# Hybrid layer: FFN, state-space and differential-attention mixer, second FFN

A Trainium2 kernel in Tile, and a series of changes to it. Each change is traced through the code, then its result is given.

The kernel normalises the activations, runs a gated FFN, a mixer that joins a state-space branch with differential attention, and a second FFN, for 256 rows of width 1024. Weights arrive in chunks through three `raw` buffers; ACT and DVE split each chunk into high and low halves in four `k4` tiles, and the PE sums three products per pair into `pj` PSUM tiles, or in `mm_n` into `bg` tiles. State-space and attention steps are generators that `Background.run` advances by estimated cost between the large products; their matmuls write `bg` PSUM tiles. All semaphores are generated from the recorded reads and writes, and `own_order(PE)` fixes the PE's order from the mixer's gate products into the second FFN. The tag `k4` has 29 slots, `pj` 3 and `bg` 5.

## The inputs

The reference program's inputs, by name, type and shape:

~~~text
x: float32 [1, 256, 1024]
ffn1_pre_g: float32 [1, 1024]
ffn1_w_gate: float32 [1, 1024, 2816]
ffn1_w_up: float32 [1, 1024, 2816]
ffn1_w_down: float32 [1, 2816, 1024]
ffn1_post_g: float32 [1, 1024]
mix_pre_g: float32 [1, 1024]
w_in: float32 [1, 1024, 10272]
gate_b: float32 [1, 2048]
ssd_conv_w: float32 [1, 4, 3072]
ssd_conv_b: float32 [1, 3072]
ssd_dt_bias: float32 [1, 32]
ssd_A_log: float32 [1, 32]
ssd_D: float32 [1, 32]
ssd_norm_g: float32 [1, 2048]
ssd_w_branch: float32 [1, 2048, 1024]
da_lambda_q1: float32 [1, 64]
da_lambda_k1: float32 [1, 64]
da_lambda_q2: float32 [1, 64]
da_lambda_k2: float32 [1, 64]
da_subln_g: float32 [1, 128]
da_w_branch: float32 [1, 1024, 1024]
w_out: float32 [1, 1024, 1024]
mix_post_g: float32 [1, 1024]
ffn2_pre_g: float32 [1, 1024]
ffn2_w_gate: float32 [1, 1024, 2816]
ffn2_w_up: float32 [1, 1024, 2816]
ffn2_w_down: float32 [1, 2816, 1024]
ffn2_post_g: float32 [1, 1024]
~~~

## The kernel

This version passes the check below.

~~~python
from contextlib import ExitStack
import concourse.bass as bass
import concourse.tile as tile
from concourse import mybir
from concourse._compat import with_exitstack
F32 = mybir.dt.float32
F32R = mybir.dt.float32r
AF = mybir.ActivationFunctionType
ALU = mybir.AluOpType
AX = mybir.AxisListType
SILU = "silu_and_others"
EXP_LN = "natural_log_exp_and_others"
SIGMOID = "sigmoid_and_others"
P = 128
T = 256
D = 1024
FF = 2816
KD = D // P
EPS = 1e-6
H_SSD = 32
H_ATT = 8
NEG = -1e30
K4_BUFS = 29
K3_BUFS = 3
K2_BUFS = 7
RAW_BUFS = 3
AHEAD = 3
WARM = 6
FILL = 8
TAIL = 3
BG_US = 2.8
@with_exitstack
def tile_hybrid_layer(ctx: ExitStack, tc: tile.TileContext, x, ffn1_pre_g, ffn1_w_gate, ffn1_w_up,
                      ffn1_w_down, ffn1_post_g, mix_pre_g, w_in, gate_b, ssd_conv_w, ssd_conv_b,
                      ssd_dt_bias, ssd_A_log, ssd_D, ssd_norm_g, ssd_w_branch, da_lambda_q1,
                      da_lambda_k1, da_lambda_q2, da_lambda_k2, da_subln_g, da_w_branch, w_out,
                      mix_post_g, ffn2_pre_g, ffn2_w_gate, ffn2_w_up, ffn2_w_down, ffn2_post_g, out):
    nc = tc.nc
    const = ctx.enter_context(tc.tile_pool(name="const", bufs=1))
    sb = ctx.enter_context(tc.tile_pool(name="sb", bufs=1))
    ps = ctx.enter_context(tc.tile_pool(name="ps", bufs=1, space=bass.MemoryType.PSUM))
    dram = ctx.enter_context(tc.tile_pool(name="dram", bufs=1, space=bass.MemoryType.DRAM))
    def k4(shape, name, dt=F32):
        return sb.tile(shape, dt, tag="k4", name=name, bufs=K4_BUFS)
    def k3(shape, name, dt=F32):
        return sb.tile(shape, dt, tag="k3", name=name, bufs=K3_BUFS)
    def k2(shape, name, dt=F32):
        return sb.tile(shape, dt, tag="k2", name=name, bufs=K2_BUFS)
    def jk(shape, name):
        return sb.tile(shape, F32, tag="jk", name=name, bufs=2)
    def tiny(n, name):
        return sb.tile([P, n], F32, tag=f"tiny{n}", name=name, bufs=10)
    def pj(name):
        return ps.tile([P, 512], F32, tag="pj", name=name, bufs=3)
    def pjt(name):
        return pj(name).rearrange("p (m t) -> p m t", m=2)
    def bg(shape, name):
        return ps.tile(shape, F32, tag="bg", name=name, bufs=5)
    chunks = []
    def t_chunk(w, k0, c0):
        chunks.append((w[k0:k0 + D, c0:c0 + T].rearrange("(j p) c -> p j c", p=P), [P, KD, T]))
    def s_chunk(w, k0, c0):
        chunks.append((w[k0:k0 + 512, c0:c0 + 512].rearrange("(j p) c -> p j c", p=P), [P, 4, 512]))
    def n_chunk(w, k0):
        chunks.append((w[k0:k0 + 2 * P, :].rearrange("(j p) c -> p j c", p=P), [P, 2, D]))
    w_in2 = w_in[0]
    Z0, XS0, B0, C0, DT0, Q0, KK0, V0, G0 = 0, 2048, 4096, 4608, 5120, 5152, 6176, 7200, 8224
    def ffn_chunks(wg, wu, wd):
        for w in (wg, wu):
            for k0 in (0, 512):
                s_chunk(w[0], k0, 0)
        for j in range(2, FF // T):
            t_chunk(wg[0], 0, j * T)
            t_chunk(wu[0], 0, j * T)
        for j in range(FF // T):
            n_chunk(wd[0], j * T)
    ffn_chunks(ffn1_w_gate, ffn1_w_up, ffn1_w_down)
    for c in range(2):
        for k0 in (0, 512):
            s_chunk(w_in2, k0, V0 + c * 512)
    for c in range(4):
        t_chunk(w_in2, 0, B0 + c * T)
    for c in range(8):
        t_chunk(w_in2, 0, XS0 + c * T)
    for c in range(8):
        t_chunk(w_in2, 0, Z0 + c * T)
    for c in range(4):
        t_chunk(w_in2, 0, Q0 + c * T)
        t_chunk(w_in2, 0, KK0 + c * T)
    for c in range(8):
        t_chunk(w_in2, 0, G0 + c * T)
    for c in range(4):
        t_chunk(ssd_w_branch[0], 0, c * T)
        t_chunk(ssd_w_branch[0], D, c * T)
    for c in range(4):
        t_chunk(da_w_branch[0], 0, c * T)
    for c in range(4):
        n_chunk(w_out[0], c * 2 * P)
    ffn_chunks(ffn2_w_gate, ffn2_w_up, ffn2_w_down)
    raws, splits = [], []
    taken = [0]
    def load_to(n):
        while len(raws) < min(n, len(chunks)):
            i = len(raws)
            src, shape = chunks[i]
            r = sb.tile(shape, F32, tag="raw", name=f"raw{i}", bufs=RAW_BUFS)
            nj = shape[1] // 4 if i == 0 else shape[1] // 2 if i < 4 else shape[1]
            for j in range(0, shape[1], nj):
                nc.sync.dma_start(r[:, j:j + nj, :], src[:, j:j + nj, :])
            raws.append(r)
    def split_steps(ahead=True):
        i = len(splits)
        load_to(i + 1)
        r, shape = raws[i], chunks[i][1]
        nj = shape[1] // 2
        his, los = [], []
        splits.append((his, los))
        for q in range(2):
            hi = k4([P, nj, shape[2]], f"whi{i}{q}", F32R)
            lo = k4([P, nj, shape[2]], f"wlo{i}{q}", F32R)
            his.append(hi)
            los.append(lo)
            n = 1 if i == 0 else nj
            for j in range(0, nj, n):
                js = slice(j, j + n)
                nc.scalar.copy(hi[:, js, :], r[:, q * nj + j:q * nj + j + n, :])
                nc.vector.tensor_sub(lo[:, js, :], r[:, q * nj + j:q * nj + j + n, :], hi[:, js, :].bitcast(F32))
                yield
        raws[i] = None
        if ahead:
            load_to(i + 1 + RAW_BUFS)
    def split_to(n):
        while len(splits) < min(n, len(chunks)):
            for _ in split_steps():
                pass
    def take(ahead=AHEAD):
        i = taken[0]
        taken[0] += 1
        split_to(i + ahead)
        his, los = splits[i]
        splits[i] = None
        nj = chunks[i][1][1] // 2
        return (lambda j: his[j // nj][:, j % nj, :], lambda j: los[j // nj][:, j % nj, :])
    def split(hi, lo, src):
        nc.scalar.copy(hi, src)
        nc.vector.tensor_sub(lo, src, hi.bitcast(F32))
    def mm_t(acc, w, act, k0=0, first=True, last=True, slot=None):
        (wh, wl), (ah, al, _) = w, act
        acc = acc if isinstance(acc, list) else [acc[:, m, :] for m in range(2)]
        for m in range(2):
            cs = slice(m * P, (m + 1) * P)
            for j in range(KD):
                nc.tensor.matmul(acc[m], wh(j)[:, cs], ah(k0 + j), start=first and j == 0, stop=False)
                nc.tensor.matmul(acc[m], wh(j)[:, cs], al(k0 + j), start=False, stop=False)
            for j in range(KD):
                nc.tensor.matmul(acc[m], wl(j)[:, cs], ah(k0 + j), start=False,
                                 stop=last and j == KD - 1)
            if slot and m == 0:
                slot()
    def mm_w(dst, name, w, act):
        (wh, wl), (ah, _, ahl) = w, act
        for m in range(2):
            acc = pj(f"{name}{m}")
            cs = slice(m * P, (m + 1) * P)
            for j in range(KD):
                if j:
                    nc.tensor.matmul(acc[:, :T], wl(j)[:, cs], ah(j), start=False, stop=False)
                nc.tensor.matmul(acc, wh(j)[:, cs], ahl(j), start=j == 0, stop=j == KD - 1)
                if not j:
                    nc.tensor.matmul(acc[:, :T], wl(j)[:, cs], ah(j), start=False, stop=False)
            nc.scalar.copy(dst[:, m, :], acc[:, T:])
            nc.vector.tensor_tensor(dst[:, m, :], acc[:, :T], dst[:, m, :], ALU.add)
    def mm_nat(acc, w, act, k0, first, last, late):
        (wh, wl), (ah, al) = w, act
        pairs = [(ah, wh), (al, wh), (ah, wl)] if late == "w" else [(ah, wh), (ah, wl), (al, wh)]
        terms = [(p, j) for j in range(4) for p in pairs[:2]] if late == "w" else \
            [(p, j) for p in pairs[:2] for j in range(4)]
        terms += [(pairs[2], j) for j in range(4)]
        for i, ((a, b), j) in enumerate(terms):
            nc.tensor.matmul(acc, a(k0 + j), b(j), start=first and i == 0, stop=last and i == 11)
    act_since, act_fence = [], [None]
    order = mybir.DependencyInfo(mybir.DependencyClass.NoSync, mybir.DependencyReason.DATA)
    def act_table(name):
        f = nc.scalar.preload_act_table_set(name)
        for prev in act_since:
            tc.add_manual_dep(f.ins, prev, order, reason="activation table")
        act_since.clear()
        act_fence[0] = f.ins.name
    def act(*args, **kw):
        a = nc.scalar.activation(*args, **kw)
        if act_fence[0] is not None:
            tc.add_manual_dep(a.ins, act_fence[0], order, reason="activation table")
        act_since.append(a.ins.name)
    order_of, ordered = [ExitStack()], [False]
    def own_order(*engines):
        if not ordered[0]:
            order_of[0].enter_context(tc.manual_schedule(engines=set(engines)))
            ordered[0] = True
    def free_order():
        order_of[0].close()
        ordered[0] = False
    PE, ACT, DVE, SP = (e.engine for e in (nc.tensor, nc.scalar, nc.vector, nc.sync))
    own_order(PE, ACT, DVE, SP)
    stage_a = const.tile([P, P], F32, name="stage_a")
    stage_b = const.tile([P, P], F32, name="stage_b")
    stage_f = const.tile([KD, P], F32, name="stage_f")
    nc.scalar.dma_start(stage_f, ffn1_pre_g[0].rearrange("(c p) -> c p", p=P))
    h = const.tile([P, 2, D], F32, name="h")
    xv = x[0].rearrange("(b p) d -> p b d", p=P)
    halves = (slice(0, 512), slice(512, D))
    for b in range(2):
        for q in range(2):
            nc.sync.dma_start(h[:, b, halves[q]], xv[:, b, halves[q]])
    load_to(RAW_BUFS)
    act_table(SILU)
    ident = const.tile([P, P], F32, name="ident")
    nc.gpsimd.memset(ident, 1.0)
    nc.gpsimd.affine_select(out=ident, in_=ident, compare_op=ALU.is_equal, fill=0.0, base=0,
                            pattern=[[-1, P]], channel_multiplier=1)
    eps_c = const.tile([P, 1], F32, name="eps_c")
    nc.gpsimd.memset(eps_c, EPS)
    nhalf = const.tile([P, 1], F32, name="nhalf")
    nc.gpsimd.memset(nhalf, -0.5)
    ones = const.tile([P, P], F32, name="ones")
    nc.gpsimd.memset(ones, 1.0)
    pw = bg([P, P], "warm")
    def warm(n):
        for i in range(n):
            nc.tensor.matmul(pw, ident, ident, start=True, stop=True)
    warm(WARM)
    cols_f = const.tile([P, KD], F32, name="cols_f")
    pt = bg([P, KD], "pt_cols_f")
    nc.tensor.transpose(pt, stage_f, ident[:KD, :KD])
    nc.vector.tensor_copy(cols_f, pt)
    cols_a = const.tile([P, P], F32, name="cols_a")
    col, gain_rows = {}, []
    row = 0
    for name, v in (("mx", mix_pre_g), ("f2", ffn2_pre_g), ("gb", gate_b),
                    ("ng", ssd_norm_g), ("cb", ssd_conv_b), ("sg", da_subln_g)):
        n = v.shape[1] // P
        gain_rows.append((row, n, v))
        col[name] = row
        row += n
    n_a = row
    uT = [None] * 2
    def new_u(tag):
        for i in range(2):
            uT[i] = sb.tile([P, 4, 2, T], F32R, tag="u8", name=f"u{i}_{tag}", bufs=2)
    act_u = (lambda j: uT[j // 4][:, j % 4, 0, :], lambda j: uT[j // 4][:, j % 4, 1, :],
             lambda j: uT[j // 4][:, j % 4, :, :])
    uh, ul, _ = act_u
    def sum_sq(ss, src, fold, name):
        junk = jk([P, 512], name)
        nc.scalar.activation(junk, src, AF.Square, scale=(fold / D) ** 0.5, accum_out=ss)
    def rstd_of(ss, fold, name):
        r = tiny(1, name)
        nc.gpsimd.tensor_scalar(r, ss[:, 0:1], ss[:, 1:2], fold * EPS, ALU.add, ALU.add)
        f = nc.gpsimd.tensor_tensor(r, r, nhalf, ALU.pow)
        last_pool[0] = f.ins
        return r
    last_pool = [None]
    def turn(b, q, src, g, to, name):
        pu = bg([P, 4, P], f"pu_{name}{b}{q}")
        for i in range(4):
            nc.tensor.transpose(pu[:, i, :], src[:, i * P:(i + 1) * P], ident)
        hi, lo = to(q)
        for i in range(4):
            nc.scalar.activation(hi[:, i, :], pu[:, i, :], AF.Identity, scale=g(q * 4 + i))
        for i in range(4):
            nc.vector.scalar_tensor_tensor(lo[:, i, :], pu[:, i, :], g(q * 4 + i), hi[:, i, :].bitcast(F32),
                                           ALU.mult, ALU.subtract)
        return pu
    def in_u(b):
        bs = slice(b * P, (b + 1) * P)
        return lambda q: (uT[q][:, :, 0, bs], uT[q][:, :, 1, bs])
    def of_block(to):
        parts = [to(q) for q in range(2)]
        return lambda j: parts[j // 4][0][:, j % 4, :], lambda j: parts[j // 4][1][:, j % 4, :]
    def rms(b, tag, eng=None):
        ss = tiny(2, f"ss_{tag}{b}")
        for q in range(2):
            src = h[:, b, halves[q]]
            if eng is nc.vector:
                nc.vector.scalar_tensor_tensor(jk([P, 512], f"sq_{tag}{b}{q}"), src, 1.0 / D, src, ALU.mult,
                                               ALU.mult, accum_out=ss[:, q:q + 1])
            else:
                sum_sq(ss[:, q:q + 1], src, 1.0, f"sq_{tag}{b}{q}")
        return rstd_of(ss, 1.0, f"r_{tag}{b}")
    def unit(b, q, r, tag, eng):
        un = k2([P, 512], f"un_{tag}{b}{q}")
        eng.tensor_scalar(un, h[:, b, halves[q]], r, None, ALU.mult)
        return un
    def diag(r, tag):
        dr = k2([P, P], f"dr_{tag}")
        last_pool[0] = nc.gpsimd.tensor_scalar(dr, ident, r, None, ALU.mult).ins
        return dr
    def rescaled(pus, r, g, tag, dr):
        dr = diag(r, tag) if dr is None else dr
        rb = bg([P, P], f"rb_{tag}")
        nc.tensor.matmul(rb, ones, dr, start=True, stop=True)
        rbs = k2([P, P], f"rbs_{tag}")
        nc.scalar.copy(rbs, rb)
        out = []
        for q in range(2):
            us = k2([P, 4, P], f"us_{tag}{q}")
            for i in range(4):
                nc.vector.scalar_tensor_tensor(us[:, i, :], pus[q][:, i, :], g(q * 4 + i), rbs, ALU.mult,
                                               ALU.mult)
            out.append(us)
        return out
    def set_u(us):
        for q in range(2):
            split(*in_u(0)(q), us[q])
    def post_norm(b, acc, pg, fold, tag):
        ss = tiny(2, f"sp_{tag}{b}")
        og = []
        for q in range(2):
            sum_sq(ss[:, q:q + 1], acc[q], fold, f"jp_{tag}{b}{q}")
            og.append(k2([P, 512], f"og_{tag}{b}{q}"))
            nc.vector.tensor_tensor(og[q], acc[q], pg[:, halves[q]], ALU.mult)
        r = rstd_of(ss, fold, f"rp_{tag}{b}")
        for q in range(2):
            hq = h[:, b, halves[q]]
            nc.vector.scalar_tensor_tensor(hq, og[q], r, hq, ALU.mult, ALU.add)
    def load_gain(v, name):
        pg = k4([P, D], name)
        nc.gpsimd.dma_start(pg, v[0].partition_broadcast(P))
        return pg
    def mm_n(acc, acts, ready, turned):
        n = len(acts) // 2
        held = []
        def one(i, w, parts):
            wh, wl = w
            for kt in range(2):
                ah, al = acts[2 * i + kt]
                for b, qs in parts:
                    ts = slice(b * P, (b + 1) * P)
                    for x_, w_ in ((ah, wh), (al, wh), (ah, wl)):
                        for q in qs:
                            nc.tensor.matmul(acc[b][q], x_[:, ts], w_(kt)[:, halves[q]],
                                             start=i == 0 and kt == 0 and x_ is ah and w_ is wh,
                                             stop=i == n - 1 and kt == 1 and w_ is wl)
        for i in range(n):
            w = take()
            if i < n - TAIL:
                one(i, w, ((0, (0, 1)), (1, (0, 1))))
            else:
                held.append((i, w))
        own_order(PE)
        for q in range(2):
            for i, w in held:
                one(i, w, ((0, (q,)),))
        ready(0)
        for q in range(2):
            for i, w in held:
                if q == 1 and i == n - TAIL:
                    turned()
                one(i, w, ((1, (q,)),))
        split_to(taken[0] + AHEAD)
        ready(1)
    class Norm:
        def __init__(self, tag, g):
            self.tag, self.g, self.pus = tag, g, []
            new_u(tag)
            self.to0 = in_u(0)
            self.dr = None
            self.left = []
        def block0(self):
            for q in range(2):
                self.turn0(q)
            self.r0 = rms(0, self.tag)
        def turn0(self, q):
            self.pus.append(turn(0, q, h[:, 0, halves[q]], self.g, self.to0, self.tag))
        def unit1(self, engs=(nc.vector, nc.vector)):
            r = rms(1, self.tag)
            self.un = [unit(1, q, r, self.tag, engs[q]) for q in range(2)]
        def turn1(self, q):
            turn(1, q, self.un[q], self.g, in_u(1), self.tag)
        def products(self, ws, evict, at, turns=((0, 0), (0, 1), (1, 0), (1, 1)), late="u"):
            n = 0
            for b, i in turns:
                act = of_block(self.to0 if b == 0 else in_u(1))
                acc = pj(f"pn_{self.tag}{b}{i}")
                for c in range(2):
                    mm_nat(acc, ws[2 * i + c], act, c * 4, c == 0, c == 1, late if b == 0 else "u")
                    n += 1
                    for f in at.get(n, ()):
                        f()
                if b == 1:
                    evict(b, i, acc, None)
                else:
                    self.left.append(lambda i=i, acc=acc: evict(0, i, acc, self.r0))
            free_order()
        def turns1(self):
            for q in range(2):
                self.turn1(q)
        def settle(self):
            for f in self.left:
                f()
            self.left.clear()
        def rescale(self):
            set_u(rescaled(self.pus, self.r0, self.g, self.tag, self.dr))
    def ffn(post_v, tag, norm, ready, turned, then, at, ws=None, **kw):
        gu = []
        gh = k4([P, 4, T], f"gh_{tag}0", F32R)
        gl = k4([P, 4, T], f"gl_{tag}0", F32R)
        gu += [(gh[:, m, :], gl[:, m, :]) for m in range(4)]
        sgs = []
        def evict(b, i, acc, r):
            if i == 0:
                sgs.append(k2([P, 512], f"sg_{tag}b{b}"))
                act(sgs[b], acc, AF.Silu, scale=1.0 if r is None else r)
            elif r is None:
                nc.vector.tensor_tensor(sgs[b], acc, sgs[b], ALU.mult)
            else:
                nc.vector.scalar_tensor_tensor(sgs[b], acc, r, sgs[b], ALU.mult, ALU.mult)
        def back(b):
            bs = slice(b * P, (b + 1) * P)
            pt_ = bg([P, 4, P], f"pt_{tag}{b}")
            for m in range(4):
                nc.tensor.transpose(pt_[:, m, :], sgs[b][:, m * P:(m + 1) * P], ident)
            split(gh[:, :, bs], gl[:, :, bs], pt_)
        norm.products(ws or [take(1) for _ in range(4)], evict,
                      {n: [f if f else lambda: back(0) for f in fs] for n, fs in at.items()}, **kw)
        back(1)
        del sgs
        then()
        for j in range(2, FF // T):
            if j % 2 == 0:
                gh = k4([P, 4, T], f"gh_{tag}{j}", F32R)
                gl = k4([P, 4, T], f"gl_{tag}{j}", F32R)
            o = (j % 2) * 2
            gu += [(gh[:, o + m, :], gl[:, o + m, :]) for m in range(2)]
            sg = k2([P, 2, T], f"sg_{tag}{j}")
            mm_w(sg, f"pg_{tag}{j}", take(), act_u)
            act(sg, sg, AF.Silu)
            su = k2([P, 2, T], f"su_{tag}{j}")
            mm_w(su, f"pup_{tag}{j}", take(), act_u)
            nc.vector.tensor_tensor(sg, su, sg, ALU.mult)
            split(gh[:, o:o + 2, :], gl[:, o:o + 2, :], sg)
        pg = load_gain(post_v, f"pg_{tag}")
        acc = [[bg([P, 512], f"acc_{tag}{b}{q}") for q in range(2)] for b in range(2)]
        def done(b):
            post_norm(b, acc[b], pg, 4.0, tag)
            ready(b)
        mm_n(acc, gu, done, turned)
    norm = Norm("f1", lambda j: cols_f[:, j:j + 1])
    raw_u = [k4([P, 4, 2, P], f"raw_u{q}", F32R) for q in range(2)]
    norm.to0 = lambda q: (raw_u[q][:, :, 0, :], raw_u[q][:, :, 1, :])
    norm.r0 = rms(0, "f1")
    r1 = rms(1, "f1", nc.vector)
    norm.un = [unit(1, q, r1, "f1", nc.gpsimd) for q in range(2)]
    norm.dr = diag(norm.r0, "f1")
    norm.turn0(0)
    for _ in split_steps(False):
        pass
    norm.turn0(1)
    warm(FILL)
    load_to(1 + RAW_BUFS)
    def gains():
        after_start.append(last_pool[0])
        with tc.issue_after(after_start[0]):
            for row, n, v in gain_rows:
                nc.gpsimd.dma_start(stage_a[row:row + n, :], v[0].rearrange("(c p) -> c p", p=P))
        pt = bg([P, P], "pt_cols")
        nc.tensor.transpose(pt[:, :n_a], stage_a[:n_a, :], ident[:n_a, :n_a])
        nc.vector.tensor_copy(cols_a[:, :n_a], pt[:, :n_a])
    after_start = []
    def next_norm(tag, name):
        g = lambda j: cols_a[:, col[name] + j:col[name] + j + 1]
        made = []
        def ready(b):
            if b == 0:
                made.append(Norm(tag, g))
            else:
                made[0].unit1()
        return made, ready, lambda: made[0].block0()
    ws = [take(1) for _ in range(2)]
    more = lambda: ws.append(take(1))
    made, ready, turned = next_norm("mx", "mx")
    ffn(ffn1_post_g, "f1", norm, ready, turned, gains,
        {1: [norm.turns1], 2: [more], 4: [norm.settle, more], 5: [norm.rescale], 7: [norm.settle, None]}, ws,
        turns=((0, 0), (1, 0), (0, 1), (1, 1)), late="w")
    norm = made[0]
    late = tc.issue_after(after_start[0])
    late.__enter__()
    nc.gpsimd.dma_start(stage_b[:96, :], ssd_conv_w[0].rearrange("k (c p) -> (k c) p", p=P))
    dsk = const.tile([P, 2], F32, name="dsk")
    nc.gpsimd.dma_start(dsk[96:112, :], ssd_D[0].rearrange("(c i) -> c i", i=2))
    nc.gpsimd.tensor_copy(stage_b[96:112, :].rearrange("p (i q) -> p i q", i=2),
                          dsk[96:112, :].unsqueeze(2).to_broadcast([16, 2, 64]))
    cols_b = const.tile([P, 112], F32, name="cols_b")
    pt = bg([P, P], "pt_cols_b")
    nc.tensor.transpose(pt[:, :112], stage_b[:112, :], ident[:112, :112])
    nc.vector.tensor_copy(cols_b, pt[:, :112])
    m3 = const.tile([P, 3, P], F32, name="m3")
    nc.gpsimd.memset(m3, 1.0)
    for i in range(2):
        nc.gpsimd.affine_select(out=m3[:, i, :], in_=m3[:, i, :], compare_op=ALU.is_ge, fill=0.0, base=0,
                                pattern=[[1, P]], channel_multiplier=-1)
    tri = m3[:, 0, :]
    after_m = const.tile([P, P], F32, name="after_m")
    nc.gpsimd.memset(after_m, 1.0)
    nc.gpsimd.affine_select(out=after_m, in_=after_m, compare_op=ALU.is_gt, fill=0.0, base=0,
                            pattern=[[-1, P]], channel_multiplier=1)
    dneg = const.tile([P, 3 * P], F32, name="dneg")
    for o, n, off in ((0, P, 0), (P, T, P)):
        v = dneg[:, o:o + n]
        nc.gpsimd.iota(v, pattern=[[1, n]], base=-off, channel_multiplier=-1,
                       allow_small_or_imprecise_dtypes=True)
        nc.gpsimd.affine_select(out=v, in_=v, compare_op=ALU.is_ge, fill=NEG, base=off,
                                pattern=[[-1, n]], channel_multiplier=1)
    dtb = const.tile([P, H_SSD], F32, name="dtb")
    nc.gpsimd.dma_start(dtb, ssd_dt_bias[0].partition_broadcast(P))
    aexp = const.tile([P, H_SSD], F32, name="aexp")
    nc.gpsimd.dma_start(aexp, ssd_A_log[0].partition_broadcast(P))
    lv = const.tile([P, 4, 64], F32, name="lv")
    for i, v in enumerate((da_lambda_q1, da_lambda_k1, da_lambda_q2, da_lambda_k2)):
        nc.gpsimd.dma_start(lv[:, i, :], v[0].partition_broadcast(P))
    late.__exit__(None, None, None)
    vt = [k4([P, 2, 512], f"v{b}") for b in range(2)]
    def evict_v(b, c, acc, r):
        if r is None:
            nc.scalar.copy(vt[c][:, b, :], acc)
        else:
            nc.scalar.activation(vt[c][:, b, :], acc, AF.Identity, scale=r)
    norm.products([take(1) for _ in range(4)], evict_v,
                  {3: [norm.turns1], 5: [norm.settle, norm.rescale]})
    wdt = k2([P, KD, H_SSD], "wdt")
    nc.gpsimd.dma_start(wdt, w_in2[:, DT0:DT0 + H_SSD].rearrange("(j p) c -> p j c", p=P))
    wdt_h = k2([P, KD, H_SSD], "wdt_h", F32R)
    wdt_l = k2([P, KD, H_SSD], "wdt_l", F32R)
    split(wdt_h, wdt_l, wdt)
    g8 = const.tile([P, 1], F32, name="g8")
    nc.vector.tensor_scalar(g8, cols_a[:, col["sg"]:col["sg"] + 1], 0.8, None, ALU.mult)
    pdt = pj("pdt")[:H_SSD, :T]
    for j in range(KD):
        nc.tensor.matmul(pdt, wdt_h[:, j, :], uh(j), start=j == 0, stop=False)
        nc.tensor.matmul(pdt, wdt_h[:, j, :], ul(j), start=False, stop=False)
        nc.tensor.matmul(pdt, wdt_l[:, j, :], uh(j), start=False, stop=j == KD - 1)
    dtT = k2([H_SSD, T], "dtT")
    nc.scalar.copy(dtT, pdt)
    ptd = bg([P, 2, H_SSD], "ptd")
    for b in range(2):
        nc.tensor.transpose(ptd[:, b, :], dtT[:, b * P:(b + 1) * P], ident[:H_SSD, :H_SSD])
    shp = [P, 2, H_SSD]
    dx = const.tile(shp, F32, name="dx")
    nc.vector.tensor_tensor(dx, ptd, dtb.unsqueeze(1).to_broadcast(shp), ALU.add)
    e = const.tile(shp, F32, name="dte")
    w2 = const.tile(shp, F32, name="dtw2")
    pol = const.tile(shp, F32, name="dtp")
    dt = const.tile(shp, F32, name="dt")
    act_table(EXP_LN)
    lp = const.tile([P, 2, 64], F32, name="lp")
    lvv = lv.rearrange("p (a b) d -> p a b d", b=2)
    tc.keep_in_program_order(nc.vector.tensor_tensor(lp, lvv[:, :, 0, :], lvv[:, :, 1, :], ALU.mult))
    ld = const.tile([P, 2], F32, name="ld")
    nc.vector.tensor_reduce(ld, lp, AX.X, ALU.add)
    act(ld, ld, AF.Exp)
    nlam = const.tile([P, 1], F32, name="nlam")
    nc.vector.tensor_sub(nlam, ld[:, 1:2], ld[:, 0:1])
    nc.vector.tensor_scalar(nlam, nlam, -0.2, None, ALU.add)
    act(aexp, aexp, AF.Exp)
    nc.scalar.activation(e, dx, AF.Abs)
    act(e, e, AF.Exp, scale=-1.0)
    act_table(SILU)
    nc.vector.tensor_scalar(w2, e, 2.0, None, ALU.add)
    nc.vector.reciprocal(w2, w2)
    nc.vector.tensor_tensor(e, e, w2, ALU.mult)
    nc.vector.tensor_tensor(w2, e, e, ALU.mult)
    nc.vector.tensor_scalar(pol, w2, 1.0 / 17, None, ALU.mult)
    for n in (15, 13, 11, 9, 7, 5, 3):
        nc.vector.scalar_tensor_tensor(pol, pol, 1.0 / n, w2, ALU.add, ALU.mult)
    nc.vector.scalar_tensor_tensor(pol, pol, 1.0, e, ALU.add, ALU.mult)
    nc.vector.tensor_scalar(dx, dx, 0.0, None, ALU.max)
    nc.vector.scalar_tensor_tensor(dt, pol, 2.0, dx, ALU.mult, ALU.add)
    av = const.tile(shp, F32, name="av")
    nc.vector.scalar_tensor_tensor(av, dt, -1.0, aexp.unsqueeze(1).to_broadcast(shp), ALU.mult, ALU.mult)
    pac = bg([P, 512], "pac")
    for b in range(2):
        nc.tensor.matmul(pac[:H_SSD, b * P:(b + 1) * P], av[:, b, :], tri, start=True, stop=True)
    nc.tensor.matmul(pac[:, 256:288], tri, av[:, 0, :], start=True, stop=True)
    nc.tensor.matmul(pac[:, 288:320], tri, av[:, 1, :], start=True, stop=True)
    nc.tensor.matmul(pac[:, 320:352], after_m, av[:, 0, :], start=True, stop=True)
    acT = k2([H_SSD, T], "acT")
    nc.scalar.copy(acT, pac[:H_SSD, :T])
    acs = const.tile([P, 3, H_SSD], F32, name="acs")
    nc.scalar.copy(acs, pac[:, 256:352].rearrange("p (a h) -> p a h", a=3))
    acd = dram.tile([H_SSD, T], F32, name="acd")
    nc.gpsimd.dma_start(acd, acT)
    cw = lambda k, c: cols_b[:, k * 24 + c:k * 24 + c + 1]
    def conv(acc, c0, dst):
        for m in range(2):
            c = c0 + m
            nc.scalar.activation(dst[:, m, :], acc[:, m, :], AF.Identity, scale=cw(3, c),
                                 bias=cols_a[:, col["cb"] + c:col["cb"] + c + 1])
            for s in (1, 2, 3):
                nc.vector.scalar_tensor_tensor(dst[:, m, s:], acc[:, m, :T - s], cw(3 - s, c), dst[:, m, s:],
                                               ALU.mult, ALU.add)
        act(dst, dst, AF.Silu)
    bT = k4([P, 4, T], "bT")
    cT = k4([P, 4, T], "cT")
    for i in range(4):
        acc = pjt(f"pbc{i}")
        mm_t(acc, take(), act_u)
        dst = (bT, cT)[i // 2]
        conv(acc, 16 + 2 * i, dst[:, (i % 2) * 2:(i % 2) * 2 + 2, :])
    cbm2 = [k4([P, 2, 3 * P], f"cbm{g}") for g in range(2)]
    cbm = [cbm2[g // 2][:, g % 2, :] for g in range(4)]
    def cb_work():
        for g in range(4):
            pc = bg([P, 3 * P], f"pcb{g}")
            nc.tensor.matmul(pc[:, P:], bT[:, g, :P], cT[:, g, :], start=True, stop=True)
            nc.tensor.matmul(pc[:, :P], bT[:, g, P:], cT[:, g, P:], start=True, stop=True)
            nc.vector.tensor_tensor(cbm[g], pc, m3.rearrange("p a b -> p (a b)"), ALU.mult)
            yield 0.5
    xs = [None] * 4
    sz = [None] * 4
    yh = [None] * 4
    yl = [None] * 4
    def ssd_work(groups):
        for g in groups:
            X = k4([P, 2, 512], f"X{g}")
            for b in range(2):
                px = bg([P, 4, P], f"px{g}{b}")
                for c in range(4):
                    nc.tensor.transpose(px[:, c, :], xs[g][:, c, b * P:(b + 1) * P], ident)
                nc.vector.tensor_tensor(
                    X[:, b, :].rearrange("p (e q) -> p e q", q=64),
                    px.rearrange("p c (e q) -> p (c e) q", q=64),
                    dt[:, b, g * 8:(g + 1) * 8].unsqueeze(2).to_broadcast([P, 8, 64]), ALU.mult)
                yield 0.6
            for hf in range(2):
                acb = k4([P, 4, T], f"acb{g}{hf}")
                r0 = g * 8 + hf * 4
                nc.gpsimd.dma_start(acb, acd[r0:r0 + 4, :].partition_broadcast(P))
                py = bg([P, 2, T], f"py{g}{hf}")
                for pr in range(2):
                    E = k3([P, 2, 3 * P], f"E{g}{hf}{pr}")
                    for i in range(2):
                        hd = r0 + pr * 2 + i
                        lh = pr * 2 + i
                        nc.vector.tensor_scalar(E[:, i, :P], acb[:, lh, P:], acs[:, 1, hd:hd + 1], 0.0,
                                                ALU.subtract, ALU.min)
                        nc.vector.tensor_scalar(E[:, i, P:T], acb[:, lh, :P], acs[:, 0, hd:hd + 1], 0.0,
                                                ALU.subtract, ALU.min)
                        act(E[:, i, T:], acb[:, lh, P:], AF.Exp, bias=acs[:, 2, hd:hd + 1])
                    act(E[:, :, :T], E[:, :, :T], AF.Exp)
                    nc.vector.tensor_tensor(E, E, cbm[g].unsqueeze(1).to_broadcast([P, 2, 3 * P]), ALU.mult)
                    c = hf * 2 + pr
                    for i in range(2):
                        xc = slice(c * P + i * 64, c * P + (i + 1) * 64)
                        os = slice(i * 64, (i + 1) * 64)
                        nc.tensor.matmul(py[os, pr, :], X[:, 0, xc], E[:, i, P:], start=True, stop=False)
                        nc.tensor.matmul(py[os, pr, P:], X[:, 1, xc], E[:, i, :P], start=False, stop=True)
                    dc = 96 + g * 4 + c
                    nc.vector.scalar_tensor_tensor(xs[g][:, c, :], xs[g][:, c, :], cols_b[:, dc:dc + 1],
                                                   py[:, pr, :], ALU.mult, ALU.add)
                    yield 1.8
    def ssd_norm(groups):
        def one(g):
            nc.vector.tensor_tensor(xs[g], xs[g], sz[g], ALU.mult)
            sq = k4([P, 4, T], f"sqy{g}")
            nc.scalar.activation(sq, xs[g], AF.Square)
            yield 1.2
            nc.vector.tensor_tensor(sq[:, 0:2, :], sq[:, 0:2, :], sq[:, 2:4, :], ALU.add)
            nc.vector.tensor_tensor(sq[:, 0, :], sq[:, 0, :], sq[:, 1, :], ALU.add)
            yield 1.1
            pn = bg([P, T], f"pn{g}")
            nc.tensor.matmul(pn, ones, sq[:, 0, :], start=True, stop=True)
            rs = sq[:, 1, :]
            act(rs, pn, AF.Ln, scale=1.0 / 512, bias=eps_c)
            act(rs, rs, AF.Exp, scale=-0.5)
            yield 0.1
            for c in range(4):
                n = col["ng"] + g * 4 + c
                nc.vector.scalar_tensor_tensor(xs[g][:, c, :], xs[g][:, c, :], cols_a[:, n:n + 1], rs,
                                               ALU.mult, ALU.mult)
            yh[g] = k4([P, 4, T], f"yh{g}", F32R)
            yl[g] = k4([P, 4, T], f"yl{g}", F32R)
            split(yh[g], yl[g], xs[g])
            xs[g] = sz[g] = None
            yield 2.8
        todo = [one(g) for g in groups]
        under_way = []
        while todo or under_way:
            if todo and len(under_way) < 2:
                under_way.append(todo.pop(0))
            for w in list(under_way):
                us = next(w, None)
                if us is None:
                    under_way.remove(w)
                else:
                    yield us
    qT = [None] * 2
    kT = [None] * 2
    oh = [None] * 2
    ol = [None] * 2
    blk = (slice(0, P), slice(P, 3 * P))
    class Head:
        def __init__(self, hd, pair):
            self.hd, self.pair = hd, pair
        def scores(self):
            hd = self.hd
            qh = qT[hd // 4][:, hd % 4, :]
            kh = kT[hd // 4][:, hd % 4, :]
            self.s = s = k3([P, 2, 3 * P], f"s{hd}")
            for m in range(2):
                ms = slice(m * 64, (m + 1) * 64)
                psc = bg([P, 3 * P], f"psc{hd}{m}")
                nc.tensor.matmul(psc[:, :P], qh[ms, :P], kh[ms, :P], start=True, stop=True)
                nc.tensor.matmul(psc[:, P:], qh[ms, P:], kh[ms, :], start=True, stop=True)
                nc.vector.scalar_tensor_tensor(s[:, m, :], dneg, 2.0 ** -(hd + 1), psc, ALU.mult, ALU.add)
            nm = tiny(6, f"nm{hd}")
            nmv = nm.rearrange("p (m b) -> p m b", b=3)
            nc.vector.tensor_reduce(nm, s.rearrange("p m (b k) -> p (m b) k", k=P), AX.X, ALU.max, negate=True)
            nc.vector.tensor_tensor(nmv[:, :, 1], nmv[:, :, 1], nmv[:, :, 2], ALU.min)
            sm = tiny(4, f"sm{hd}")
            self.smv = smv = sm.rearrange("p (m b) -> p m b", b=2)
            for m in range(2):
                for qb in range(2):
                    act(s[:, m, blk[qb]], s[:, m, blk[qb]], AF.Exp, bias=nmv[:, m, qb:qb + 1],
                        accum_out=smv[:, m, qb:qb + 1])
        def combine(self):
            s, smv = self.s, self.smv
            c = tiny(2, f"c{self.hd}")
            nc.vector.reciprocal(c, smv[:, 1, :])
            nc.vector.scalar_tensor_tensor(c, c, nlam, smv[:, 0, :], ALU.mult, ALU.mult)
            nc.vector.scalar_tensor_tensor(self.pair.eps[:, self.hd % 2, :], smv[:, 0, :], EPS, smv[:, 0, :],
                                           ALU.mult, ALU.mult)
            for qb in range(2):
                s0 = s[:, 0, blk[qb]]
                nc.vector.scalar_tensor_tensor(s0, s[:, 1, blk[qb]], c[:, qb:qb + 1], s0, ALU.mult, ALU.add)
        def turn(self):
            pa = bg([P, 3 * P], f"pa{self.hd}")
            for i3 in range(3):
                nc.tensor.transpose(pa[:, i3 * P:(i3 + 1) * P], self.s[:, 0, i3 * P:(i3 + 1) * P], ident)
            self.aT = k2([P, 3 * P], f"aT{self.hd}")
            nc.scalar.copy(self.aT, pa)
            self.s = None
        def values(self):
            i, aT = self.hd % 2, self.aT
            if i == 0:
                self.pair.po = bg([P, 2, 2, P], f"po{self.hd // 2}")
            po = self.pair.po
            hs = slice((self.hd % 4) * P, (self.hd % 4 + 1) * P)
            vh = vt[self.hd // 4]
            nc.tensor.matmul(po[:, i, 0, :], aT[:, :P], vh[:, 0, hs], start=True, stop=True)
            nc.tensor.matmul(po[:, i, 1, :], aT[:, P:T], vh[:, 0, hs], start=True, stop=False)
            nc.tensor.matmul(po[:, i, 1, :], aT[:, T:], vh[:, 1, hs], start=False, stop=True)
    class Pair:
        def __init__(self, hp):
            self.hp = hp
            self.eps = tiny(4, f"eps{hp}").rearrange("p (i b) -> p i b", b=2)
        def norm(self):
            po = self.po.rearrange("p i b e -> p (i b) e")
            self.o = k2([P, 4, P], f"o{self.hp}")
            nc.scalar.activation(self.o, po, AF.Square)
            r = tiny(4, f"ro{self.hp}")
            nc.vector.tensor_reduce(r, self.o, AX.X, ALU.add)
            nc.vector.scalar_tensor_tensor(r, r, 1.0 / P, self.eps.rearrange("p i b -> p (i b)"), ALU.mult,
                                           ALU.add)
            act(r, r, AF.Ln)
            act(r, r, AF.Exp, scale=-0.5)
            nc.vector.tensor_tensor(self.o, po, r.unsqueeze(2).to_broadcast([P, 4, P]), ALU.mult)
        def turn(self):
            hp = self.hp
            pt = bg([P, 4, P], f"pto{hp}")
            for i in range(4):
                nc.tensor.transpose(pt[:, i, :], self.o[:, i, :], ident)
            if hp % 2 == 0:
                oh[hp // 2] = k4([P, 4, T], f"oh{hp}", F32R)
                ol[hp // 2] = k4([P, 4, T], f"ol{hp}", F32R)
            o = (hp % 2) * 2
            hi, lo = (w[hp // 2][:, o:o + 2, :].rearrange("p i t -> p (i t)") for w in (oh, ol))
            pt = pt.rearrange("p i t -> p (i t)")
            nc.scalar.activation(hi, pt, AF.Identity, scale=g8)
            nc.vector.scalar_tensor_tensor(lo, pt, g8, hi.bitcast(F32), ALU.mult, ALU.subtract)
    def att_work():
        pairs = [Pair(hp) for hp in range(4)]
        heads = [Head(hd, pairs[hd // 2]) for hd in range(H_ATT)]
        for n in range(H_ATT + 2):
            if n < H_ATT:
                heads[n].scores()
                yield 2.3
            if 0 < n <= H_ATT:
                heads[n - 1].turn()
            if n < H_ATT:
                heads[n].combine()
            yield 1.3
            if 0 < n <= H_ATT:
                heads[n - 1].values()
                if n % 2 == 0:
                    pairs[n // 2 - 1].norm()
                    yield 1.8
            if n >= 3 and n % 2 == 1:
                pairs[(n - 3) // 2].turn()
                yield 0.8
    class Background:
        def __init__(self):
            self.q, self.due = [], 0.0
        def add(self, g):
            self.q.append(g)
        def run(self, us):
            self.due += us
            while self.due > 0 and self.q:
                try:
                    self.due -= next(self.q[0])
                except StopIteration:
                    self.q.pop(0)
            if not self.q:
                self.due = 0.0
        def drain(self):
            self.run(10 ** 6)
    back = Background()
    back.add(cb_work())
    for g in range(4):
        xs[g] = k4([P, 4, T], f"xs{g}")
        for i in range(2):
            acc = pjt(f"pxs{g}{i}")
            mm_t(acc, take(), act_u)
            conv(acc, g * 4 + i * 2, xs[g][:, i * 2:i * 2 + 2, :])
            back.run(0.4)
    act_table(EXP_LN)
    back.add(ssd_work(range(4)))
    for g in range(4):
        sz[g] = k4([P, 4, T], f"sz{g}")
        for i in range(2):
            acc = pjt(f"pz{g}{i}")
            mm_t(acc, take(), act_u)
            nc.scalar.copy(sz[g][:, i * 2:i * 2 + 2, :], acc)
            back.run(BG_US)
    act_table(SILU)
    for g in range(4):
        act(sz[g], sz[g], AF.Silu)
    act_table(EXP_LN)
    back.add(ssd_norm(range(4)))
    for c in range(4):
        if c % 2 == 0:
            qT[c // 2] = k4([P, 4, T], f"q{c}")
            kT[c // 2] = k4([P, 4, T], f"k{c}")
        o = (c % 2) * 2
        acc = pjt(f"pq{c}")
        mm_t(acc, take(), act_u)
        nc.scalar.activation(qT[c // 2][:, o:o + 2, :], acc, AF.Copy, scale=0.125)
        back.run(BG_US)
        acc = pjt(f"pk{c}")
        mm_t(acc, take(), act_u)
        nc.scalar.copy(kT[c // 2][:, o:o + 2, :], acc)
        back.run(BG_US)
    back.add(att_work())
    own_order(PE)
    def slot():
        back.run(BG_US / 2)
    def gates(half):
        tiles = []
        for c in range(4):
            if c % 2 == 0:
                tiles.append(k4([P, 4, T], f"gt{half}{c}"))
            acc = pjt(f"pgt{half}{c}")
            mm_t(acc, take(), act_u, slot=slot)
            for m in range(2):
                n = col["gb"] + half * 8 + c * 2 + m
                nc.scalar.activation(tiles[-1][:, (c % 2) * 2 + m, :], acc[:, m, :], AF.Identity,
                                     bias=cols_a[:, n:n + 1])
            slot()
        return tiles
    gt0, gt1 = gates(0), gates(1)
    act_table(SIGMOID)
    for t in gt0 + gt1:
        act(t, t, AF.Sigmoid)
    act_table(EXP_LN)
    while yl[3] is None:
        back.run(0.1)
    act_y = (lambda j: yh[j // 4][:, j % 4, :], lambda j: yl[j // 4][:, j % 4, :], None)
    for c in range(4):
        acc = [pj(f"pws{c}{m}")[:, :T] for m in range(2)]
        mm_t(acc, take(), act_y, 0, True, False, slot)
        slot()
        mm_t(acc, take(), act_y, KD, False, True, slot)
        for m in range(2):
            t = gt0[c // 2][:, (c % 2) * 2 + m, :]
            nc.vector.tensor_tensor(t, acc[m], t, ALU.mult)
        slot()
    del act_y
    yh = yl = None
    back.drain()
    act_table(SILU)
    act_o = (lambda j: oh[j // 4][:, j % 4, :], lambda j: ol[j // 4][:, j % 4, :], None)
    mg = []
    for c in range(4):
        acc = pjt(f"pwd{c}")
        mm_t(acc, take(), act_o)
        cs = slice((c % 2) * 2, (c % 2) * 2 + 2)
        t0, t1 = gt0[c // 2][:, cs, :], gt1[c // 2][:, cs, :]
        nc.vector.tensor_tensor(t1, acc, t1, ALU.mult)
        nc.vector.tensor_tensor(t1, t1, t0, ALU.add)
        if c % 2 == 0:
            mh = k4([P, 4, T], f"mh{c}", F32R)
            ml = k4([P, 4, T], f"ml{c}", F32R)
        split(mh[:, cs, :], ml[:, cs, :], t1)
        mg += [(mh[:, cs.start + m, :], ml[:, cs.start + m, :]) for m in range(2)]
    pg = load_gain(mix_post_g, "pg_mx")
    acc = [[bg([P, 512], f"acc_mx{b}{q}") for q in range(2)] for b in range(2)]
    made, ready, turned = next_norm("f2", "f2")
    def mixed(b):
        post_norm(b, acc[b], pg, 1.0, "mxp")
        ready(b)
    mm_n(acc, mg, mixed, turned)
    ov = out[0].rearrange("(b p) d -> p b d", p=P)
    def store(b):
        for q, eng in enumerate((nc.sync, nc.scalar)):
            eng.dma_start(ov[:, b, halves[q]], h[:, b, halves[q]])
    norm = made[0]
    ffn(ffn2_post_g, "f2", norm, store, lambda: None, lambda: None,
        {3: [norm.turns1], 5: [norm.settle, norm.rescale], 7: [None]})
    free_order()
_INS = ['x', 'ffn1_pre_g', 'ffn1_w_gate', 'ffn1_w_up', 'ffn1_w_down', 'ffn1_post_g', 'mix_pre_g', 'w_in',
        'gate_b', 'ssd_conv_w', 'ssd_conv_b', 'ssd_dt_bias', 'ssd_A_log', 'ssd_D', 'ssd_norm_g',
        'ssd_w_branch', 'da_lambda_q1', 'da_lambda_k1', 'da_lambda_q2', 'da_lambda_k2', 'da_subln_g',
        'da_w_branch', 'w_out', 'mix_post_g', 'ffn2_pre_g', 'ffn2_w_gate', 'ffn2_w_up', 'ffn2_w_down',
        'ffn2_post_g']
_OUTS = [((1, 256, 1024), 'float32')]
def kernel(**inputs):
    import numpy as _np
    import concourse.bacc as _bacc
    import concourse.tile as _tile
    from concourse import mybir as _mybir
    from concourse.bass_utils import run_bass_kernel_spmd as _run
    nc = _bacc.Bacc("TRN2", target_bir_lowering=False, num_devices=1)
    arrays, args = {}, []
    for name in _INS:
        a = _np.ascontiguousarray(inputs[name])
        arrays[f"in_{name}_dram"] = a
        args.append(nc.dram_tensor(f"in_{name}_dram", a.shape, _mybir.dt.from_np(a.dtype), kind="ExternalInput").ap())
    for i, (shape, dtype) in enumerate(_OUTS):
        dt = _mybir.dt.from_np(_np.dtype(dtype))
        args.append(nc.dram_tensor(f"out_{i}_dram", shape, dt, kind="ExternalOutput").ap())
    with _tile.TileContext(nc) as tc:
        tile_hybrid_layer(tc, *args)
    r = _run(nc, [arrays], core_ids=[0])
    got = tuple(r.results[0][f"out_{i}_dram"] for i in range(len(_OUTS)))
    return got[0]
~~~

## The check

Each version is built for the chip and then run in the instruction-level simulator with its race detector on. The run must end, and the outputs must be finite and agree with the reference within bounds. A version can fail by a data race (a PSUM bank conflict among them), a semaphore race, a deadlock, NaN or inf, wrong values, a read of memory that it has not written, or a refusal by the build. The simulator fills memory that was never written with NaN and refuses most reads of bytes that still belong to an earlier tile. Tile gives a tile its slot at its first write; tiles of one tag take their slots in the order in which the code first writes them, while other ready work may be reordered; a deadlock over slots is found when the kernel is built.

## Change 1, to the kernel above

~~~diff
--- before.py
+++ after.py
@@ -155,8 +155,6 @@
             for j in range(KD):
                 nc.tensor.matmul(acc[m], wl(j)[:, cs], ah(k0 + j), start=False,
                                  stop=last and j == KD - 1)
-            if slot and m == 0:
-                slot()
     def mm_w(dst, name, w, act):
         (wh, wl), (ah, _, ahl) = w, act
         for m in range(2):
~~~

The change removes the `slot()` call that `mm_t` made between its two column halves, so from `gates` on background work advances only at the callers' own `slot()` calls, the `yl[3]` loop and `back.drain()`. Two things are to be checked: whether the `k4` tiles in their new order of first writes can all get slots, and whether `yh`, `yl`, `oh` and `ol` are fully written before `mm_t` reads them.

Calls before `gates` pass no `slot`, so their order stands. From there on only the PE has a fixed order, and every background step follows a complete `mm_t`, whose chunk has had its last read: two chunks, 8 `k4` tiles, remain. Beside them stand `vt` 2, `qT` and `kT` 4, gates at most 4, and two tiles per SSD group (`xs` with `sz`, `sq`, or `yh` with `yl`), plus one during a split: 2+4+4+9+8 = 27 of 29. After `take()` it is 2+4+4+8+12 = 30. The thirtieth belongs to the chunk two ahead and waits for the coming `mm_t`, which reads resident tiles.

The runs give 16×2.8 + 16×1.4 = 67.2. `ssd_work` costs 33.6 and `ssd_norm` 20.8, leaving 12.8 of the 16.2 that precede the first `Pair.turn()`, so `oh` and `ol` start in the drain, with `yh` and `yl` free.

`yl[3]` is set in the step that issues its `split`, and groups 0 to 2 run ahead of group 3. `act_o` is read only after `back.drain()` has emptied the queue. All four arrays are complete when read.

Verdict: it passes the check.

Result: the version passed the check.

## Change 2, on top of change 1

~~~diff
--- before.py
+++ after.py
@@ -669,7 +669,7 @@
             rs = sq[:, 1, :]
             act(rs, pn, AF.Ln, scale=1.0 / 512, bias=eps_c)
             act(rs, rs, AF.Exp, scale=-0.5)
-            yield 0.1
+            yield 1.0
             for c in range(4):
                 n = col["ng"] + g * 4 + c
                 nc.vector.scalar_tensor_tensor(xs[g][:, c, :], xs[g][:, c, :], cols_a[:, n:n + 1], rs,
@@ -861,7 +861,7 @@
                 n = col["gb"] + half * 8 + c * 2 + m
                 nc.scalar.activation(tiles[-1][:, (c % 2) * 2 + m, :], acc[:, m, :], AF.Identity,
                                      bias=cols_a[:, n:n + 1])
-            slot()
+            back.run(BG_US)
         return tiles
     gt0, gt1 = gates(0), gates(1)
     act_table(SIGMOID)
@@ -873,13 +873,13 @@
     act_y = (lambda j: yh[j // 4][:, j % 4, :], lambda j: yl[j // 4][:, j % 4, :], None)
     for c in range(4):
         acc = [pj(f"pws{c}{m}")[:, :T] for m in range(2)]
-        mm_t(acc, take(), act_y, 0, True, False, slot)
-        slot()
-        mm_t(acc, take(), act_y, KD, False, True, slot)
+        mm_t(acc, take(), act_y, 0, True, False)
+        back.run(BG_US)
+        mm_t(acc, take(), act_y, KD, False, True)
         for m in range(2):
             t = gt0[c // 2][:, (c % 2) * 2 + m, :]
             nc.vector.tensor_tensor(t, acc[m], t, ALU.mult)
-        slot()
+        back.run(BG_US)
     del act_y
     yh = yl = None
     back.drain()
~~~

The change raises one `ssd_norm` yield from 0.1 to 1.0 and replaces the `slot()` calls in `gates` and the `pws` loop with `back.run(BG_US)`, dropping the loop's `slot` arguments. Two things are to be checked: whether the `acc` partial sums survive background matmuls issued between the two `mm_t` calls, and whether the new interleaving lets every `k4` and `bg` tile get its slot under the fixed PE order.

Each `pws` tile is `[P, 512]` fp32, one 2 KiB bank, and `pj` 3 plus `bg` 5 fill the 8 banks separately. Background matmuls and transposes write only `bg` tiles. By the Trainium skill's page on PSUM, the matmul that opens a group clears written bits only in its own bank. The second `mm_t` has `first` False, so it adds to both sums, and the two `acc` tiles lie in different banks.

Every `back.run(BG_US)` follows a whole `mm_t`, with 8 weight tiles held. Before `gates`, where the raised yield also moves `ssd_norm` steps, no gate tiles stand yet; in `gates` the peak is `vt` 2, `qT` and `kT` 4, gates 4, SSD groups 8, weights 8: 26 of 29. The runs sum to 67.2 after `gates` and 89.6 after the loop. `ssd_work` 33.6 and `ssd_norm` 24.4 put the first `Pair.turn()` at 74.2 and the third at 93.8, so only one `oh`/`ol` pair meets live `yh` and `yl`: 2+2+4+8+2+8 = 26. `take()` asks for 30; the excess one belongs to a later chunk and waits for an `mm_t` on resident tiles. From `gates` through `back.drain()`, one `bg` tile, `po`, spans steps and every other is read by ACT or DVE at once, within 5.

Verdict: it passes the check.

Result: the version passed the check.

## Change 3, to the kernel above

This one passes the check and is taken as given; later changes start from it.

~~~diff
--- before.py
+++ after.py
@@ -29,6 +29,8 @@
 FILL = 8
 TAIL = 3
 BG_US = 2.8
+SLOT_US = 1.55
+BREAK, STOP = object(), object()
 @with_exitstack
 def tile_hybrid_layer(ctx: ExitStack, tc: tile.TileContext, x, ffn1_pre_g, ffn1_w_gate, ffn1_w_up,
                       ffn1_w_down, ffn1_post_g, mix_pre_g, w_in, gate_b, ssd_conv_w, ssd_conv_b,
@@ -144,17 +146,16 @@
     def split(hi, lo, src):
         nc.scalar.copy(hi, src)
         nc.vector.tensor_sub(lo, src, hi.bitcast(F32))
-    def mm_t(acc, w, act, k0=0, first=True, last=True, slot=None):
+    def mm_t(acc, w, act, k0=0, first=True, last=True, slot=None, ks=range(KD)):
         (wh, wl), (ah, al, _) = w, act
         acc = acc if isinstance(acc, list) else [acc[:, m, :] for m in range(2)]
         for m in range(2):
             cs = slice(m * P, (m + 1) * P)
-            for j in range(KD):
-                nc.tensor.matmul(acc[m], wh(j)[:, cs], ah(k0 + j), start=first and j == 0, stop=False)
+            for j in ks:
+                nc.tensor.matmul(acc[m], wh(j)[:, cs], ah(k0 + j), start=first and j == ks[0], stop=False)
                 nc.tensor.matmul(acc[m], wh(j)[:, cs], al(k0 + j), start=False, stop=False)
-            for j in range(KD):
-                nc.tensor.matmul(acc[m], wl(j)[:, cs], ah(k0 + j), start=False,
-                                 stop=last and j == KD - 1)
+            for j in ks:
+                nc.tensor.matmul(acc[m], wl(j)[:, cs], ah(k0 + j), start=False, stop=last and j == ks[-1])
             if slot and m == 0:
                 slot()
     def mm_w(dst, name, w, act):
@@ -666,6 +667,7 @@
             nc.vector.tensor_tensor(sq[:, 0:2, :], sq[:, 0:2, :], sq[:, 2:4, :], ALU.add)
             nc.vector.tensor_tensor(sq[:, 0, :], sq[:, 0, :], sq[:, 1, :], ALU.add)
             yield 1.1
+            yield BREAK
             pn = bg([P, T], f"pn{g}")
             nc.tensor.matmul(pn, ones, sq[:, 0, :], start=True, stop=True)
             rs = sq[:, 1, :]
@@ -772,10 +774,12 @@
                 oh[hp // 2] = k4([P, 4, T], f"oh{hp}", F32R)
                 ol[hp // 2] = k4([P, 4, T], f"ol{hp}", F32R)
             o = (hp % 2) * 2
+            turned_pairs[0] += 1
             hi, lo = (w[hp // 2][:, o:o + 2, :].rearrange("p i t -> p (i t)") for w in (oh, ol))
             pt = pt.rearrange("p i t -> p (i t)")
             nc.scalar.activation(hi, pt, AF.Identity, scale=g8)
             nc.vector.scalar_tensor_tensor(lo, pt, g8, hi.bitcast(F32), ALU.mult, ALU.subtract)
+    turned_pairs = [0]
     def att_work():
         pairs = [Pair(hp) for hp in range(4)]
         heads = [Head(hd, pairs[hd // 2]) for hd in range(H_ATT)]
@@ -787,12 +791,15 @@
                 heads[n - 1].turn()
             if n < H_ATT:
                 heads[n].combine()
-            yield 1.3
+                yield 1.3
+            yield BREAK
             if 0 < n <= H_ATT:
                 heads[n - 1].values()
                 if n % 2 == 0:
                     pairs[n // 2 - 1].norm()
                     yield 1.8
+                    if n == H_ATT:
+                        yield BREAK
             if n >= 3 and n % 2 == 1:
                 pairs[(n - 3) // 2].turn()
                 yield 0.8
@@ -804,10 +811,14 @@
         def run(self, us):
             self.due += us
             while self.due > 0 and self.q:
-                try:
-                    self.due -= next(self.q[0])
-                except StopIteration:
+                step = next(self.q[0], STOP)
+                if step is STOP:
                     self.q.pop(0)
+                elif step is BREAK:
+                    if us < 10 ** 6:
+                        break
+                else:
+                    self.due -= step
             if not self.q:
                 self.due = 0.0
         def drain(self):
@@ -851,7 +862,7 @@
     back.add(att_work())
     own_order(PE)
     def slot():
-        back.run(BG_US / 2)
+        back.run(SLOT_US)
     def gates(half):
         tiles = []
         for c in range(4):
@@ -884,16 +895,25 @@
         slot()
     del act_y
     yh = yl = None
+    while turned_pairs[0] < 3:
+        back.run(0.1)
+    act_o = (lambda j: oh[j // 4][:, j % 4, :], lambda j: ol[j // 4][:, j % 4, :], None)
+    w0, acc0 = take(), [pj(f"pwd0{m}")[:, :T] for m in range(2)]
+    mm_t(acc0, w0, act_o, 0, True, False, slot, range(6))
+    slot()
     back.drain()
     act_table(SILU)
-    act_o = (lambda j: oh[j // 4][:, j % 4, :], lambda j: ol[j // 4][:, j % 4, :], None)
     mg = []
     for c in range(4):
-        acc = pjt(f"pwd{c}")
-        mm_t(acc, take(), act_o)
+        acc = pjt(f"pwd{c}") if c else acc0
+        mm_t(acc, w0 if c == 0 else take(), act_o, 0, c > 0, True, None, range(KD) if c else range(6, KD))
         cs = slice((c % 2) * 2, (c % 2) * 2 + 2)
         t0, t1 = gt0[c // 2][:, cs, :], gt1[c // 2][:, cs, :]
-        nc.vector.tensor_tensor(t1, acc, t1, ALU.mult)
+        if c:
+            nc.vector.tensor_tensor(t1, acc, t1, ALU.mult)
+        else:
+            for m in range(2):
+                nc.vector.tensor_tensor(t1[:, m, :], acc[m], t1[:, m, :], ALU.mult)
         nc.vector.tensor_tensor(t1, t1, t0, ALU.add)
         if c % 2 == 0:
             mh = k4([P, 4, T], f"mh{c}", F32R)
~~~

## Change 4, on top of change 3

~~~diff
--- before.py
+++ after.py
@@ -862,7 +862,7 @@
     back.add(att_work())
     own_order(PE)
     def slot():
-        back.run(SLOT_US)
+        back.run(BG_US / 2)
     def gates(half):
         tiles = []
         for c in range(4):
@@ -895,25 +895,16 @@
         slot()
     del act_y
     yh = yl = None
-    while turned_pairs[0] < 3:
-        back.run(0.1)
-    act_o = (lambda j: oh[j // 4][:, j % 4, :], lambda j: ol[j // 4][:, j % 4, :], None)
-    w0, acc0 = take(), [pj(f"pwd0{m}")[:, :T] for m in range(2)]
-    mm_t(acc0, w0, act_o, 0, True, False, slot, range(6))
-    slot()
     back.drain()
     act_table(SILU)
+    act_o = (lambda j: oh[j // 4][:, j % 4, :], lambda j: ol[j // 4][:, j % 4, :], None)
     mg = []
     for c in range(4):
-        acc = pjt(f"pwd{c}") if c else acc0
-        mm_t(acc, w0 if c == 0 else take(), act_o, 0, c > 0, True, None, range(KD) if c else range(6, KD))
+        acc = pjt(f"pwd{c}")
+        mm_t(acc, take(), act_o)
         cs = slice((c % 2) * 2, (c % 2) * 2 + 2)
         t0, t1 = gt0[c // 2][:, cs, :], gt1[c // 2][:, cs, :]
-        if c:
-            nc.vector.tensor_tensor(t1, acc, t1, ALU.mult)
-        else:
-            for m in range(2):
-                nc.vector.tensor_tensor(t1[:, m, :], acc[m], t1[:, m, :], ALU.mult)
+        nc.vector.tensor_tensor(t1, acc, t1, ALU.mult)
         nc.vector.tensor_tensor(t1, t1, t0, ALU.add)
         if c % 2 == 0:
             mh = k4([P, 4, T], f"mh{c}", F32R)
~~~

The change returns `slot` to `BG_US / 2` and computes the first `pwd` product whole after `back.drain()`, keeping the `BREAK` yields and the `ks` parameter. Two things are to be checked: whether `back.drain()` runs past every `BREAK` so that `oh` and `ol` are complete before `mm_t` reads them, and whether the `k4` tiles get slots in the resulting order of first writes.

`drain` calls `run(10 ** 6)`. On a `BREAK` the test `us < 10 ** 6` is false, so the loop goes on, and `due` stays positive until the queue is empty. All four `Pair.turn()` calls are therefore issued before `act_o` is read. With the default `ks`, `mm_t` opens each half at `j == 0` and closes it at 7.

A `slot()` can fall between the halves of an `mm_t`, when 12 weight tiles are held. The last `yh`/`yl` pair is written so, in the third product of `gates(0)`: `vt` 2, `qT` and `kT` 4, one gate tile, SSD groups 9, weights 12, together 28 of 29. The first `oh`/`ol` pair falls in the fourth slot of `pws`, because the `BREAK` at `n` 3 ends the third; that slot follows a whole `mm_t`, so 2+2+4+8+2+8 = 26. The third turn needs 33.6+20.8+35.8 = 90.2, while the slots reach 44.8 + 32×1.4 = 89.6, so the second pair starts in the drain, after the last read of `yh` and `yl`. Where `take()` passes 29, the excess tiles belong to the chunk two ahead and wait only for an `mm_t` on resident tiles.

Verdict: it passes the check.

Result: the version passed the check.

## Change 5, on top of change 3

~~~diff
--- before.py
+++ after.py
@@ -798,8 +798,6 @@
                 if n % 2 == 0:
                     pairs[n // 2 - 1].norm()
                     yield 1.8
-                    if n == H_ATT:
-                        yield BREAK
             if n >= 3 and n % 2 == 1:
                 pairs[(n - 3) // 2].turn()
                 yield 0.8
~~~

The change removes the `BREAK` that `att_work` yielded after the last pair's `norm()`, leaving the one yielded at the next `n`. Two things are to be checked: whether the last pair's `turn()` precedes the reads of `oh` and `ol` at `j` 6 and 7, and whether the `acc0` sums stay intact wherever that pair's transposes fall among the matmuls.

Pair 3 writes `oh[1]` and `ol[1]` at `o = 2`, blocks 2:4, which are `j` 6 and 7. After its `norm()` the generator yields 1.8, then the one remaining `BREAK` at `n` 9, then runs `turn()`. The first call into `acc0` is limited to `range(6)`, so it reads only up to block 1 of `oh[1]`, written by pair 2 in the step that brings `turned_pairs[0]` to 3. Blocks 6 and 7 are read in the call after `back.drain()`, which ignores `BREAK` and empties the queue. Whether `turn()` runs in a slot or in the drain, it is coded before those reads, and its blocks are disjoint from those the other half of `acc0` reads.

The transposes of that `turn()` write `pto3`, a `bg` tile, while `acc0` holds two `pj` tiles; each tile has its own bank. The PSUM page of the Trainium skill limits the clearing of written bits to the bank an opening matmul writes, so the sums survive between `m` 0 and `m` 1. The transposes wait for `self.o`, made by ACT and DVE from `po`, which the PE wrote earlier, so the fixed PE order closes no circle.

Verdict: it passes the check.

Result: the version passed the check.

## Change 6, on top of change 3

~~~diff
--- before.py
+++ after.py
@@ -151,11 +151,12 @@
         acc = acc if isinstance(acc, list) else [acc[:, m, :] for m in range(2)]
         for m in range(2):
             cs = slice(m * P, (m + 1) * P)
-            for j in ks:
-                nc.tensor.matmul(acc[m], wh(j)[:, cs], ah(k0 + j), start=first and j == ks[0], stop=False)
+            for j in range(KD):
+                nc.tensor.matmul(acc[m], wh(j)[:, cs], ah(k0 + j), start=first and j == 0, stop=False)
                 nc.tensor.matmul(acc[m], wh(j)[:, cs], al(k0 + j), start=False, stop=False)
-            for j in ks:
-                nc.tensor.matmul(acc[m], wl(j)[:, cs], ah(k0 + j), start=False, stop=last and j == ks[-1])
+            for j in range(KD):
+                nc.tensor.matmul(acc[m], wl(j)[:, cs], ah(k0 + j), start=False,
+                                 stop=last and j == KD - 1)
             if slot and m == 0:
                 slot()
     def mm_w(dst, name, w, act):
~~~

The change makes both loops in `mm_t` run over `range(KD)`, with start and stop flags at 0 and `KD - 1`, while `ks` stays in the signature and at the call sites. Two things are to be checked: whether every `oh` and `ol` slice read by the first call into `acc0` is already written, and whether each `j` enters `acc0` exactly once over both calls.

The first call into `acc0` passes `range(6)`, but the loops no longer use `ks`, so at `m` 0 they reach `j` 6 and read `ah(6)`, block 2 of `oh[1]`, the tile named `oh2`. Blocks 2:4 of it are written only by pair 3's `turn()`; pair 2 writes 0:2.

Between the third and fourth turns `att_work` yields `BREAK` three times: at `n` 8, after the last `norm()`, and at `n` 9. Each ends a `run`. The third turn needs 33.6 + 20.8 + 35.8 = 90.2 of budget. The runs up to the first slot of the last `pws` product give 16×2.8 + 29×1.55 = 89.75. The third turn thus lies in one of the three remaining slots or in the `while` loop, and the fourth needs three further runs. The next slot after those comes only behind `m` 0.

So the matmul at `j` 6 reads bytes of a recycled `k4` slot that `oh2` has not written, still those of the slot's earlier tile. A second fault lies behind it: the call after the drain repeats every `j`, adding each term a second time, but it is issued later than this read.

Verdict: it reads memory that it has not written, or goes out of bounds.

Result: the version read memory that it had not written, or went out of bounds.

~~~text
RuntimeError: Attempt to read data for sbuf tensor oh2_5546 (id: 650) accessed memory that's potentially conflicting with
  - whi791_5277 (line 46, id: 623)
~~~
